# A change to a kernel

A Trainium2 kernel in raw Bass. Each change is traced through the code before it is run; then its result is given, and at the end why.

## The inputs

From the reference program:

~~~python
D_MODEL = 1024
BATCH = 1
SEQ = 1024
DEPTH = 2
N_HEADS = 16
HEAD_DIM = 64
ROPE_THETA = 10000.0
RMS_EPS = 1e-6
NEG_INF = -1e30
BIG = 1e30
NSA_KV_GROUPS = 2
CMP_BLOCK = 32
CMP_STRIDE = 16
CMP_HIDDEN = 256
SEL_BLOCK = 64
SEL_TOP_N = 16
WINDOW = 512
NSA_Q_BLOCK = 32
DSA_KV_RANK = 256
IDX_HEADS = 8
IDX_DIM = 64
DSA_TOP_K_MAX = 256
DSA_Q_BLOCK = 128
D_FF = 2816
CONV_WIDTH = 3
NSA_Q_W = N_HEADS * HEAD_DIM
NSA_KV_W = NSA_KV_GROUPS * HEAD_DIM
NSA_IN_W = NSA_Q_W + 6 * NSA_KV_W + 3 * N_HEADS
DSA_IN_W = N_HEADS * HEAD_DIM + DSA_KV_RANK + IDX_HEADS * IDX_DIM + IDX_DIM + IDX_HEADS
N_NSA = (DEPTH + 1) // 2
N_DSA = DEPTH // 2
kernel_name = "hybrid_nsa_dsa_convffn_trunk"
_drawn_inputs = setup_inputs
def setup_inputs(seed: int = 0) -> dict:
    key = jax.random.key(seed)
    ks = jax.random.split(key, 20)
    dh = HEAD_DIM
    def nrm(k, shape, scale):
        return jax.random.normal(k, shape, dtype=jnp.float32) * scale
    return {
        "x": nrm(ks[0], (BATCH, SEQ, D_MODEL), 1.0),
        "norm_g": 1.0 + nrm(ks[1], (DEPTH, 4, D_MODEL), 0.02),
        "nsa_w_in": nrm(ks[2], (N_NSA, D_MODEL, NSA_IN_W), D_MODEL ** -0.5),
        "nsa_cmp_pe_k": nrm(ks[3], (N_NSA, CMP_BLOCK, dh), 0.1),
        "nsa_cmp_w1_k": nrm(ks[4], (N_NSA, CMP_BLOCK * dh, CMP_HIDDEN), (CMP_BLOCK * dh) ** -0.5),
        "nsa_cmp_w2_k": nrm(ks[5], (N_NSA, CMP_HIDDEN, dh), CMP_HIDDEN ** -0.5),
        "nsa_cmp_pe_v": nrm(ks[6], (N_NSA, CMP_BLOCK, dh), 0.1),
        "nsa_cmp_w1_v": nrm(ks[7], (N_NSA, CMP_BLOCK * dh, CMP_HIDDEN), (CMP_BLOCK * dh) ** -0.5),
        "nsa_cmp_w2_v": nrm(ks[8], (N_NSA, CMP_HIDDEN, dh), CMP_HIDDEN ** -0.5),
        "nsa_w_out": nrm(ks[9], (N_NSA, N_HEADS * dh, D_MODEL), (N_HEADS * dh) ** -0.5),
        "dsa_w_in": nrm(ks[10], (N_DSA, D_MODEL, DSA_IN_W), D_MODEL ** -0.5),
        "dsa_kv_norm": 1.0 + nrm(ks[11], (N_DSA, DSA_KV_RANK), 0.02),
        "dsa_w_uk": nrm(ks[12], (N_DSA, DSA_KV_RANK, dh), DSA_KV_RANK ** -0.5),
        "dsa_w_uv": nrm(ks[13], (N_DSA, DSA_KV_RANK, dh), DSA_KV_RANK ** -0.5),
        "dsa_w_out": nrm(ks[14], (N_DSA, N_HEADS * dh, D_MODEL), (N_HEADS * dh) ** -0.5),
        "ffn_w_up": nrm(ks[15], (DEPTH, D_MODEL, 2 * D_FF), D_MODEL ** -0.5),
        "ffn_conv_w": nrm(ks[16], (DEPTH, CONV_WIDTH, 2 * D_FF), CONV_WIDTH ** -0.5),
        "ffn_conv_b": nrm(ks[17], (DEPTH, 2 * D_FF), 0.02),
        "ffn_w_down": nrm(ks[18], (DEPTH, D_FF, D_MODEL), D_FF ** -0.5),
    }
def setup_inputs(seed=0):
    import zlib
    import numpy as np
    out = dict(_drawn_inputs(seed))
    spreads = {}
    factors = {'nsa_cmp_pe_k': 2.682, 'dsa_kv_norm': 4.97}
    for name, (base, spread) in spreads.items():
        noise = np.random.default_rng([zlib.crc32(name.encode()), seed]).standard_normal(out[name].shape)
        drawn = base * np.exp(spread * noise) if base else spread * noise
        out[name] = __import__('jax').numpy.asarray(drawn.astype(out[name].dtype))
    for name, factor in factors.items():
        out[name] = (out[name] * factor).astype(out[name].dtype)
    return out
~~~

## The kernel

This version passes the check below. Parts that the changes do not touch are left out, as marked.

~~~python
import concourse.bass as bass
from concourse import mybir
from collections import namedtuple
from contextlib import ExitStack
F32 = mybir.dt.float32
F32R = mybir.dt.float32r
BF16 = mybir.dt.bfloat16
I32 = mybir.dt.int32
I16 = mybir.dt.int16
U16 = mybir.dt.uint16
ALU = mybir.AluOpType
ACT = mybir.ActivationFunctionType
# ... lines 13 to 31 left out
class WeightPlan:
# ... lines 33 to 46 left out
    def loop(self, slots, count, free, done):
        period = len(slots)
        infos = []
        for b, (raw, split) in enumerate(slots):
# ... lines 51 to 55 left out
            before = sum(1 for c in same_raw if c <= b)
# ... lines 57 to 108 left out
class AttentionPlan:
# ... lines 110 to 122 left out
    def step(self, us):
        if us >= self.begin[-1]:
            return self.NU + int((us - self.begin[-1]) / 1.5)
        return max(sum(b <= us for b in self.begin) - 1, 0)
    def place_peaks(self):
# ... lines 128 to 134 left out
        self.first_peaks = sum(p.r == 0 for p in self.peaks)
# ... lines 136 to 155 left out
        self.total = {r: sum(p.r <= r for p in self.peaks) for r in range(ROUNDS)}
        cmp_peaks = "cmp" in self.kinds
        self.extra = {r: (2 * (r + 1) if cmp_peaks else 0) + sum(hf for _, hf in self.order[:r + 1])
# ... lines 159 to 182 left out
def trunk(nc, A, out):
    ctx = ExitStack()
    with ctx:
        def semaphore(name):
# ... lines 187 to 208 left out
        N = {}
# ... lines 210 to 219 left out
        for name in ("COS", "SIN"):
# ... lines 221 to 225 left out
        for name, shape, dt in (
                ("QF", [P, HALF], F32),
                ("ROT", [P, HALF], F32), ("VT", [P, 2, HALF], F32),
# ... lines 229 to 295 left out
        for name, shape, dt in (
                ("COS", [P, T], F32), ("SIN", [P, T], F32), ("QS", [P, 2, 2, IQ], F32R),
                ("QF", [P, IQ], F32), ("ROT", [P, IQ], F32), ("KIH", [P, T], F32R),
# ... lines 299 to 320 left out
        PS = ctx.enter_context(nc.psum_tensor("PS", [P, 8, HALF], F32))
        def bank(b):
            return PS[:, b, :]
# ... lines 324 to 333 left out
        k0_mm = semaphore("k0_mm")
# ... lines 335 to 353 left out
        L0["kv"] = [plan.one(n % 2, n % 3, (k0_mm, 2 * n + 2)) for n in range(7)]
# ... lines 355 to 374 left out
        def load(sp, info, src, shape=None, it=0):
# ... lines 376 to 381 left out
        def split(pool, info, it=0, after=False):
# ... lines 383 to 389 left out
            nc.gpsimd.tensor_tensor(TOUCH[:, :], WR[:, r, 0:1], WR[:, r, 0:1], ALU.mult)
            nc.gpsimd.tensor_scalar(WH[:, s, :], WR[:, r, :], 1.0, 0.0, ALU.mult,
# ... lines 392 to 435 left out
        n_sq, n_acc, n_sum, n_root, n_rec, n_y, n_x, n_h, n_hh, n_hl = (
            [semaphore(f"n_{what}{hf}") for hf in range(2)]
            for what in ("sq", "acc", "sum", "root", "rec", "y", "x", "h", "hh", "hl"))
# ... lines 439 to 497 left out
        def post_apply_dve(dve, site, hf, d0, d1):
# ... lines 499 to 501 left out
            for x in range(d0, d1 + 1):
                if x < d1:
                    y = Y[b - 1][:, x, tokens(hf)]
                    nc.vector.scalar_tensor_tensor(
                        out=y, in0=y, scalar=g_col(*gains[site, "post"], x), in1=RT[b][:, hf, :],
                        op0=ALU.mult, op1=ALU.mult).then_inc(n_y[hf], 1)
# ... lines 508 to 512 left out
        def pre_apply_dve(dve, site, hf, dt):
# ... lines 514 to 516 left out
            nc.vector.scalar_tensor_tensor(
                out=SQ[b][:, 2 + dt % 3, :], in0=XT[b][:, dt, tokens(hf)],
                scalar=g_col(*gains[site, "pre"], dt), in1=RT[b][:, hf, :], op0=ALU.mult,
                op1=ALU.mult).then_inc(n_h[hf], 1)
# ... lines 521 to 549 left out
        def first_norm_dve(dve):
            for hf in range(2):
                reciprocal_dve(dve, 0, "pre", hf)
                for dt in range(DT):
                    nc.vector.scalar_tensor_tensor(
                        out=SQ[0][:, hf, dt, :], in0=XT[0][:, dt, tokens(hf)],
                        scalar=g_col(0, 0, dt), in1=RT[0][:, hf, :], op0=ALU.mult,
                        op1=ALU.mult).then_inc(n_h[hf], 1)
# ... lines 558 to 570 left out
        a_rot, a_t1, a_t2, a_qf, a_qhi, a_qlo, a_ready, a_pk, a_md, a_mc, a_me, a_ex, a_pv, a_ov = (
            semaphore("a_" + x) for x in ("rot", "t1", "t2", "qf", "qhi", "qlo", "ready", "pk", "md",
                                          "mc", "me", "ex", "pv", "ov"))
        a_rc, a_rr, a_tm, a_tt, a_hh, a_hl, a_zero = (
            semaphore("a_" + x) for x in ("rc", "rr", "tm", "tt", "hh", "hl", "zero"))
# ... lines 576 to 578 left out
        class Layer:
            def __init__(self, n, B, ns, infos, keys, group):
# ... lines 581 to 583 left out
                self.B, self.ns, self.infos, self.keys, self.group = B, ns, infos, keys, group
                before = plans[:n]
                nb = sum(x.nb for x in before)
# ... lines 587 to 590 left out
                self.qk0 = sum(x.NU for x in before)
                self.pk0 = sum(len(x.ring) for x in before)
                self.md0 = sum(len(x.peaks) for x in before)
                self.mc0 = sum(x.extra[ROUNDS - 1] for x in before)
# ... lines 595 to 597 left out
                self.rc0 = sum(ROUNDS * x.nb for x in before if x.nb > 1)
                self.tt0 = sum(ROUNDS * (x.nb - 1) for x in before)
                self.hl0 = ROUNDS * n
                self.slot0 = [80 * n * len(range(x, ROUNDS, 3)) for x in range(3)]
                self.chain0 = [80 * sum(len(range(x, ROUNDS * p.nb, s)) for p, s in zip(before, (3, 2)))
# ... lines 603 to 614 left out
        def rotate_act(dst, src, scale=1.0):
# ... lines 616 to 681 left out
        def peak_pe(pe, a, y, x):
# ... lines 683 to 691 left out
            else:
                k0, w = peak_keys(a, p)
                KA = a.B[a.keys[p.kind][0]]
# ... lines 695 to 720 left out
        def scores_pe(pe, a, u):
# ... lines 722 to 739 left out
            else:
                dst = both_parts(PS[:, u % 3, :], n)
                KA, KB = (B[x] for x in a.keys[n.kind][0:2])
                keys = slice(n.kb * P, (n.kb + 1) * P)
# ... lines 744 to 752 left out
                nc.tensor.matmul(dst, KA[:, g, keys], both_heads(a, WH, n), start=True, stop=False)
                last = nc.tensor.matmul(dst, KB[:, g, keys], both_heads(a, WL, n),
# ... lines 755 to 761 left out
        def values_pe(pe, a, u):
# ... lines 763 to 771 left out
            else:
                if n.first and n.g >= 2:
                    pe.wait_ge(a_ov, a.ov0 + n.g - 1)
                V = B[a.keys[n.kind][2]]
# ... lines 776 to 903 left out
        def sums_dve(dve, a, rb):
# ... lines 905 to 914 left out
            nc.vector.tensor_tensor(R5, R4, a.B["G4"][:, hf, gate:gate + 4:3, :],
                                    ALU.mult).then_inc(a_rr, 1)
        def apply_dve(dve, a, rb):
# ... lines 918 to 924 left out
            nc.vector.tensor_tensor(T if b == 0 else TMP, a.B["OP"][:, slot, :], a.B["RB"][:, slot, :],
                                    ALU.mult).then_inc(a_tm, 1)
# ... lines 927 to 1200 left out
        def convolve_dve(dve, n, g, t):
# ... lines 1202 to 1207 left out
            nc.vector.scalar_tensor_tensor(
                out=C, in0=B["U"][:, vg, 1:1 + HALF], scalar=tap(n, 1, ch, vg), in1=C,
                op0=ALU.mult, op1=ALU.add).then_inc(f.ce, 1)
            dve.wait_ge(f.ce, q + 1)
            nc.vector.scalar_tensor_tensor(
                out=C, in0=B["U"][:, vg, 0:HALF], scalar=tap(n, 0, ch, vg), in1=C,
                op0=ALU.mult, op1=ALU.add).then_inc(f.cv, 1)
            if ffn_place(g) + t + 3 < TILES:
                low_split_dve(dve, ffn_tile(n, ffn_place(g) + t + 3))
        def hidden_dve(dve, n, g, c):
            gg, B = GROUPS * n + g, FF[n]
            dve.wait_ge(f.gl, 2 * gg + c + 1)
            nc.vector.tensor_tensor(B["CV"][:, c, :], B["CV"][:, c, :], B["CG"][:, c, :],
                                    ALU.mult).then_inc(f.mu, 1)
# ... lines 1222 to 1419 left out
        def outputs_dve(dve):
# ... lines 1421 to 1423 left out
            for x in range(8):
# ... lines 1425 to 1427 left out
                nc.vector.scalar_tensor_tensor(out=XO[:, x, :], in0=bank(4 + x % 3),
                                               scalar=RT[2][:, 0, t:t + 1], in1=XO[:, x, :],
                                               op0=ALU.mult, op1=ALU.add).then_inc(xo_ev[0], 1)
# ... lines 1431 to 1450 left out
        sem0 = {name: semaphore("k0_" + name) for name in (
            "trig", "consts", "zero", "ev", "rope", "rh", "rl", "vtr", "vdone", "gs", "gex", "xf", "xh", "xl",
            "gelu", "gh", "gl", "c2", "c2ev", "w2", "w2h", "w2l", "chain")}
        KEY_TILES = {2: ("KSA", "KSB"), 4: ("KWA", "KWB")}
# ... lines 1455 to 1461 left out
        def prep0_sp(sp):
            S = sem0
            for j in range(2, 7):
                load(sp, L0["kv"][j], columns("nsa_w_in", kv_columns(j)), DT)
            sp.wait_ge(saved, 16)
            for hf in range(2):
                normalized(sp, hf, 0)
            for dst, src in ((N["COS"][:, :], "c_cos"), (N["SIN"][:, :], "c_sin")):
                sp.dma_start(dst, A[src]).then_inc(S["trig"], 16)
            for dst, src in ((N["IDB"][:, :].bitcast(U16), "c_identb"),
                             (N["MZ"][:, 0:P].bitcast(U16), "c_win"),
                             (N["MZ"][:, 4 * P:5 * P].bitcast(U16), "c_tri"),
                             (N["CMPM"][:, :, 0:DH].bitcast(U16), "c_cmp"),
                             (N["CMPM"][:, :, DH:2 * DH].bitcast(U16), "c_cmp")):
                sp.dma_start(dst, A[src]).then_inc(S["consts"], 16)
            for kv, name in enumerate(("nsa_cmp_w2_k", "nsa_cmp_w2_v")):
                sp.dma_start(N["W2F"][:, kv, :, :],
                             A[name][0].rearrange("(a p) d -> p a d", p=P)).then_inc(S["w2"], 16)
            for kv, name in enumerate(("nsa_cmp_w1_k", "nsa_cmp_w1_v")):
                src = A[name][0].rearrange("(s p) n -> p s n", p=P)
                for j in range(4):
                    load(sp, L0["w1"][4 * kv + j], src[:, 4 * j:4 * j + 4, :], 4)
                load(sp, L0["q"][kv], nsa_q(kv), DT)
            for m in range(PAIRS):
                if m + 2 < PAIRS:
                    load(sp, L0["q"][m + 2], nsa_q(m + 2), DT)
                for k in (2 * m, 2 * m + 1):
                    if k == 10:
                        load_queries_sp(sp, A0, 0)
                    if k == 14:
                        rows_sp(sp, A0, 0)
                    save_queries_sp(sp, A0, k, N["QHQ"][:, k % 2, :], N["QLQ"][:, k % 2, :])
                    if k == 6:
                        sp.wait_ge(S["vdone"], 4)
                        sp.dma_start(gate_save.rearrange("g (f t) -> g f t", f=2),
                                     N["VT"][80:128, :, :]).then_inc(S["gs"], 16)
                        sp.wait_ge(S["gs"], 16)
                        sp.dma_start(gate_save.rearrange("(h b) t -> h b t", b=3)[:, 0, 0:31],
                                     N["ONB"][0:NH, DH:DH + 31]).then_inc(S["gs"], 16)
                    if k == 7:
                        sp.wait_ge(S["gs"], 32)
                        for hf in range(2):
                            sp.dma_start(N["G4"][:, hf, :, :],
                                         gate_save[:, tokens(hf)].rearrange("g (p j) -> p g j", j=4)
                                         ).then_inc(S["gs"], 16)
                    if k in (12, 14):
                        load_queries_sp(sp, A0, k // 2 - 5)
        def prep0_pool(pool):
            a = A0
            for x in L0["kv"] + L0["w1"][0:4] + L0["q"][0:1] + L0["w1"][4:8] + L0["q"][1:2]:
                split(pool, x)
            for k in range(ROUNDS):
                pool.wait_ge(a_rot, a.q0 + k + 1)
                rot = N["ROTQ"][:, k % 2, :]
                nc.gpsimd.tensor_tensor(rot, rot, N["SIN"][:, tokens(k % 2)],
                                        ALU.mult).then_inc(a_t2, 1)
                if k % 2 and k // 2 + 2 < PAIRS:
                    split(pool, L0["q"][k // 2 + 2])
                if k in (13, 14):
                    rows_zero_pool(pool, a, k - 13)
        def block_high(q):
            x = (N["XH"][:, 0], N["XH"][:, 1], N["XH2"][:, :])[q % 3]
            return x.rearrange("p s g d -> p (s g d)")
        def block_low(q):
            x = (N["XL"][:, 0], N["XL"][:, 1], N["XL2"][:, :])[q % 3]
            return x.rearrange("p s g d -> p (s g d)")
        def block_raw(q):
            return N["XF"][:, q % 2].rearrange("p s g d -> p (s g d)")
        def prep0_pe(pe):
            S, a = sem0, A0
            def value_transposes(v):
                j = {0: 3, 1: 5}[v // 2]
                pe.wait_ge(S["ev"], 2 * j + v % 2 + 1)
                if v >= 2:
                    pe.wait_ge(S["gex"], v - 1)
                for blk in range(4):
                    last = nc.tensor.transpose(PS[:, 4 + v % 2, blk * P:(blk + 1) * P],
                                               N["VT"][:, v % 2, blk * P:(blk + 1) * P], IDENT[:, :])
                last.then_inc(S["vtr"], 1)
            for u in range(14):
                j, hf = FIRST_HALVES[u] if u < 4 else (u // 2, u % 2)
                pe.wait_ge(w_split, L0["kv"][j]["n"] + 1)
# ... lines 1544 to 1549 stand in the diff
                if u >= 2 and (u - 2) // 2 in VAL_TILES:
                    value_transposes(2 * VAL_TILES[(u - 2) // 2] + u % 2)
            for q in range(8):
                kv, j = q // 4, q % 4
                info = L0["w1"][q]
                if q == 4:
                    for k in range(2):
                        project_queries_pe(pe, a, k, 6 + k)
                pe.wait_ge(w_split, info["n"] + 1)
                pe.wait_ge(S["xl"], q + 1)
                if j == 0:
                    pe.wait_ge(S["ev"], 12 + 2 * kv)
                for st in range(4):
                    for ht in range(2):
                        c = st * 256 + ht * P
                        s = slice(st * P, (st + 1) * P)
                        last = product(PS[:, 2 - 2 * kv + ht, 0:P], WH[:, info["split"], c:c + P],
                                       WL[:, info["split"], c:c + P],
                                       block_high(q)[:, s], block_low(q)[:, s],
                                       j == 0 and st == 0, j == 3 and st == 3)
                last.then_inc(c_mm, 1)
            pe.wait_ge(S["gex"], 4)
            def compress(kv):
                pe.wait_ge(S["w2l"], 1)
                pe.wait_ge(S["gl"], kv + 1)
                GH, GL = N["GH"], N["GL"]
                for ht in range(2):
                    if kv == 0:
                        last = product(PS[:, 4, 0:P],
                                       N["W2H"][:, 0, ht, :, :].rearrange("p a d -> p (a d)"),
                                       N["W2L"][:, 0, ht, :, :].rearrange("p a d -> p (a d)"),
                                       GH[:, ht, :], GL[:, ht, :], ht == 0, ht == 1)
                    else:
                        last = product(PS[:, 5, 0:DH], GH[:, ht, :], GL[:, ht, :],
                                       N["W2H"][:, 1, ht, 0, :], N["W2L"][:, 1, ht, 0, :],
                                       ht == 0, ht == 1)
                last.then_inc(S["c2"], 1)
            compress(0)
            for k in range(2, ROUNDS):
                pe.wait_ge(a_t1, a.q0 + k - 1)
                project_queries_pe(pe, a, k, 6 + k % 2)
                if k == 3:
                    compress(1)
                if k in EARLY_PEAKS:
                    if k == 12:
                        pe.wait_ge(a_ready, a.ready)
                        pe.wait_ge(S["rl"], 5)
                        pe.wait_ge(S["rh"], 9)
                    early_peaks_pe(pe, a, *EARLY_PEAKS[k])
        def prep0_act(act):
            S, a = sem0, A0
            act.wait_ge(saved, 16)
            for hf in range(2):
                normalized(act, hf, 0)
            act.wait_ge(S["zero"], 1)
            def high(q):
                act.wait_ge(S["xf"], q + 1)
                if q >= 3:
                    act.wait_ge(c_mm, q - 2)
                if q == 2:
                    act.wait_ge(S["rh"], 8)
                    act.wait_ge(S["rl"], 4)
                nc.scalar.activation(block_high(q), block_raw(q), ACT.Copy).then_inc(S["xh"], 1)
            keys = 0
            for u in range(15):
                if u == 12:
                    high(0)
                if u == 13:
                    high(1)
                    high(2)
                if u < 14:
                    j, hf = u // 2, u % 2
                    act.wait_ge(k0_mm, u + 1)
                    src = bank(u % 4)
                    tok = slice(hf * HALF, (hf + 1) * HALF)
                    if j < 2:
                        for g in range(2):
                            nc.scalar.activation(N["KC2"][0:64, j, g, tok], src[64 * g:64 * g + 64, :],
                                                 ACT.Copy)
                            o = 1 - hf
                            last = nc.scalar.activation(
                                N["KC2"][64:128, j, g, hf * HALF - hf:(hf + 1) * HALF - 1],
                                src[64 * g:64 * g + 64, o:HALF], ACT.Copy)
# ... lines 1633 to 1641 stand in the diff
                        nc.scalar.activation(KA[0:64, 0, tok], N["QF"][0:64, :], ACT.Copy)
                        nc.scalar.activation(KB[64:128, 1, tok], N["QF"][64:128, :],
                                             ACT.Copy).then_inc(S["rh"], 1)
                        nc.scalar.activation(KB[64:128, 0, tok], N["QF"][0:64, :], ACT.Copy)
                        nc.scalar.activation(KA[0:64, 1, tok], N["QF"][64:128, :],
                                             ACT.Copy).then_inc(S["rh"], 1)
                        keys += 1
                    elif j in VAL_TILES:
                        v = 2 * VAL_TILES[j] + hf
                        if v >= 2:
                            act.wait_ge(S["vtr"], v - 1)
                        nc.scalar.activation(N["VT"][:, v % 2, :], src, ACT.Copy).then_inc(S["ev"], 1)
                    else:
                        act.wait_ge(S["vtr"], 3 + hf)
                        nc.scalar.activation(N["VT"][64:128, hf, :], src[64:128, :], ACT.Exp,
                                             scale=-1.0).then_inc(S["ev"], 1)
                if u >= 2 and (u - 2) // 2 in VAL_TILES:
                    j, hf = (u - 2) // 2, u % 2
                    v = 2 * VAL_TILES[j] + hf
                    act.wait_ge(S["vtr"], v + 1)
                    blocks = bank(4 + v % 2)
                    V = N["VS"] if j == 3 else N["VW"]
                    nc.scalar.activation(V[:, :, 4 * hf:4 * hf + 4, 0:DH],
                                         blocks.rearrange("p (b g d) -> p g b d", b=4, g=2),
                                         ACT.Copy).then_inc(S["gex"], 1)
            act.wait_ge(S["w2"], 32)
            for half in range(2):
                last = nc.scalar.activation(N["W2H"][:, :, :, half, :], N["W2F"][:, :, :, :], ACT.Copy)
            last.then_inc(S["w2h"], 1)
            GF = N["W2F"][:, :, :, :].rearrange("p v a d -> p (v a d)").rearrange("p (a n) -> p a n", a=2)
            def gelu(kv):
                act.wait_ge(c_mm, 4 * kv + 4)
                if kv == 0:
                    act.wait_ge(S["w2l"], 1)
                if kv == 1:
                    act.wait_ge(S["c2"], 1)
                nc.scalar.activation(GF, PS[:, 2 - 2 * kv:4 - 2 * kv, 0:P],
                                     ACT.Gelu_apprx_tanh).then_inc(S["gelu"], 1)
                act.wait_ge(S["gelu"], kv + 1)
                nc.scalar.activation(N["GH"][:, :, :], GF, ACT.Copy).then_inc(S["gh"], 1)
            def rotated(k):
                act.wait_ge(proj, a.q0 + k + 1)
                if k == 0:
                    act.wait_ge(S["xf"], 8)
                if k >= 2:
                    act.wait_ge(a_qf, a.q0 + k - 1)
                rotate_act(N["ROTQ"][:, k % 2, :], bank(6 + k % 2), 0.125).then_inc(a_rot, 1)
            for q in range(3, 6):
                high(q)
            gelu(0)
            high(6)
            for k in range(2):
                rotated(k)
            high(7)
            gelu(1)
            act.wait_ge(S["rl"], 4)
            act.wait_ge(S["rh"], 8)
            nc.scalar.activation(N["QF"][:, 0:P], PS[:, 4, 0:P], ACT.Copy)
            rotate_act(N["ROT"][:, 0:P], PS[:, 4, 0:P]).then_inc(S["c2ev"], 1)
            act.wait_ge(S["rope"], 5)
            keys = N["QF"][:, 0:P].rearrange("p (g n) -> p g n", g=2)
            nc.scalar.activation(N["KCA"][0:64, :, DH:2 * DH], keys[0:64], ACT.Copy)
            nc.scalar.activation(N["KCB"][64:128, :, DH:2 * DH], keys[64:128],
                                 ACT.Copy).then_inc(S["rh"], 1)
            for k in range(1, ROUNDS + 1):
                if 2 <= k < ROUNDS:
                    rotated(k)
                if k == ROUNDS - 1:
                    rows_act(act, a, a.plan.first_peaks, 0)
                if k >= 1:
                    act.wait_ge(a_qf, a.q0 + k)
                    if k >= 3:
                        act.wait_ge(a_saved[(k - 1) % 2], a.saved0 + 32 * ((k - 1) // 2))
                    nc.scalar.activation(N["QHQ"][:, (k - 1) % 2, :], N["QFQ"][:, (k - 1) % 2, :],
                                         ACT.Copy).then_inc(a_qhi, 1)
                if k == 5:
                    act.wait_ge(S["c2"], 2)
                    for g in range(2):
                        src = PS[64 * g:64 * g + 64, 5, 0:DH]
                        nc.scalar.activation(N["VC"][0:64, g, 0:DH], src, ACT.Copy)
                        last = nc.scalar.activation(N["VC"][64:128, g, DH:2 * DH], src, ACT.Copy)
                    last.then_inc(a_ready, 1)
        def prep0_dve(dve):
            S, a = sem0, A0
            dve.wait_ge(saved, 16)
            for hf in range(2):
                normalized(dve, hf, 0)
            nc.vector.memset(N["XF"][:, :, :, :, :], 0.0)
            nc.vector.memset(N["MZ"][:, P:4 * P], 0.0)
            nc.vector.memset(N["ONB"][:, :], 0.0)
            nc.vector.memset(N["VC"][:, :, :], 0.0)
            nc.vector.memset(N["KCA"][:, :, :].bitcast(F32), 0.0)
            nc.vector.memset(N["KCB"][:, :, :].bitcast(F32), 0.0)
            nc.vector.memset(N["KSB"][0:64, :, :].bitcast(F32), 0.0)
            nc.vector.memset(N["KWB"][0:64, :, :].bitcast(F32), 0.0)
            nc.vector.memset(N["VS"][:, :, :, DH:P], 1.0)
            nc.vector.memset(N["VW"][:, :, :, DH:P], 1.0).then_inc(S["zero"], 1)
            dve.wait_ge(S["zero"], 1)
            nc.vector.memset(N["ONB"][0:64, 0:64], 1.0)
            nc.vector.memset(N["ONB"][64:128, 64:128], 1.0)
            nc.vector.memset(N["KSB"][0:1, :, :].bitcast(F32), -1.0)
            nc.vector.memset(N["KWB"][0:2, :, :].bitcast(F32), -1.0)
            nc.vector.memset(N["KCB"][0:3, :, DH:2 * DH].bitcast(F32), -1.0).then_inc(S["zero"], 1)
            dve.wait_ge(S["zero"], 2)
            nc.vector.memset(N["KWB"][0:1, :, :].bitcast(F32), 0.0)
            nc.vector.memset(N["KCB"][0:2, :, DH:2 * DH].bitcast(F32), 0.0).then_inc(S["zero"], 1)
            dve.wait_ge(S["zero"], 3)
            steps = [0]
            def link(instruction):
                instruction.then_inc(S["chain"], 1)
                steps[0] += 1
                dve.wait_ge(S["chain"], steps[0])
            keys = 0
            for u in range(15):
                if u < 14 and u // 2 in KEY_TILES:
# ... lines 1757 to 1765 stand in the diff
                    dve.wait_ge(S["rh"], 2 * keys + 1)
                    KA, KB = (N[x] for x in KEY_TILES[j])
                    nc.vector.tensor_tensor(KA[64:128, 0, tok], QF[0:64, :],
                                            KA[0:64, 0, tok].bitcast(F32), ALU.subtract)
                    last = nc.vector.tensor_tensor(KA[64:128, 1, tok], QF[64:128, :],
                                                   KB[64:128, 1, tok].bitcast(F32), ALU.subtract)
                    last.then_inc(S["rl"], 1)
                    keys += 1
            dve.wait_ge(S["ev"], 4)
            def block(q):
                kv, j = q // 4, q % 4
                pe_cols = COLS[:, PEK + 16 * kv + 4 * j:PEK + 16 * kv + 4 * j + 4]
                if q >= 2:
                    dve.wait_ge(S["xl"], q - 1)
                for g in range(2):
                    src = N["KC2"][:, kv, g, 8 * j:8 * j + 16 * NCMP].rearrange(
                        "p (n s) -> p s n", s=16)[:, 0:8:2, :]
                    last = nc.vector.tensor_tensor(N["XF"][:, q % 2, :, g, 0:NCMP], src,
                                                   pe_cols.unsqueeze(2).broadcast_to([P, 4, NCMP]),
                                                   ALU.add)
                last.then_inc(S["xf"], 1)
            def low(q):
                dve.wait_ge(S["xh"], q + 1)
                if q >= 3:
                    dve.wait_ge(c_mm, q - 2)
                nc.vector.tensor_tensor(block_low(q), block_raw(q), block_high(q).bitcast(F32),
                                        ALU.subtract).then_inc(S["xl"], 1)
            GF = N["W2F"][:, :, :, :].rearrange("p v a d -> p (v a d)").rearrange("p (a n) -> p a n", a=2)
            def gelu_low(kv):
                dve.wait_ge(S["gh"], kv + 1)
                nc.vector.tensor_tensor(N["GL"][:, :, :], GF, N["GH"][:, :, :].bitcast(F32),
                                        ALU.subtract).then_inc(S["gl"], 1)
            def turned(k):
                dve.wait_ge(a_rot, a.q0 + k + 1)
                if k >= 2:
                    dve.wait_ge(a_qlo, a.q0 + k - 1)
                nc.vector.scalar_tensor_tensor(out=N["QFQ"][:, k % 2, :], in0=bank(6 + k % 2),
                                               scalar=0.125, in1=N["COS"][:, tokens(k % 2)],
                                               op0=ALU.mult, op1=ALU.mult).then_inc(a_t1, 1)
            def summed_query(k):
                dve.wait_ge(a_t1, a.q0 + k + 1)
                dve.wait_ge(a_t2, a.q0 + k + 1)
                nc.vector.tensor_tensor(N["QFQ"][:, k % 2, :], N["QFQ"][:, k % 2, :],
                                        N["ROTQ"][:, k % 2, :], ALU.add).then_inc(a_qf, 1)
            block(0)
            block(1)
            for q in range(6):
                low(q)
                block(q + 2)
                if q == 2:
                    dve.wait_ge(S["w2h"], 1)
                    for half in range(2):
                        last = nc.vector.tensor_tensor(N["W2L"][:, :, :, half, :], N["W2F"][:, :, :, :],
                                                       N["W2H"][:, :, :, half, :].bitcast(F32),
                                                       ALU.subtract)
                    last.then_inc(S["w2l"], 1)
            gelu_low(0)
            low(6)
            turned(0)
            turned(1)
            low(7)
            summed_query(0)
            gelu_low(1)
            dve.wait_ge(S["c2ev"], 1)
            QF, ROT = (N[x][:, 0:P].rearrange("p (g n) -> p g n", g=2) for x in ("QF", "ROT"))
            cos, sin = (N[x][:, 31:31 + 63 * 16 + 1:16].unsqueeze(1).broadcast_to([P, 2, DH])
                        for x in ("COS", "SIN"))
            link(nc.vector.tensor_tensor(QF, QF, cos, ALU.mult))
            link(nc.vector.tensor_tensor(ROT, ROT, sin, ALU.mult))
            nc.vector.tensor_tensor(QF, QF, ROT, ALU.add).then_inc(S["rope"], 1)
            dve.wait_ge(S["rope"], 5)
            dve.wait_ge(S["rh"], 9)
            nc.vector.tensor_tensor(N["KCA"][64:128, :, DH:2 * DH], QF[64:128],
                                    N["KCB"][64:128, :, DH:2 * DH].bitcast(F32),
                                    ALU.subtract).then_inc(S["rl"], 1)
            for k in range(1, ROUNDS + 1):
                if k == 11:
                    dve.wait_ge(S["gs"], 64)
                    dve.wait_ge(S["consts"], 80)
                    dve.wait_ge(c_mm, 8)
# ... lines 1846 to 1859 left out
                if 3 <= k < 7:
# ... lines 1861 to 1863 left out
                    link(nc.vector.tensor_scalar(gate, gate, 1.0, None, ALU.add))
# ... lines 1865 to 1867 left out
        sem1 = {name: semaphore("k1_" + name) for name in (
            "consts", "wkv", "ev", "rope", "rh", "rl", "vtr", "vdone", "sq", "sum", "root", "cn",
# ... lines 1870 to 1879 left out
        QUERY, TURNED = M["QF"][:, 0:HALF], M["ROT"][:, 0:HALF]
# ... lines 1881 to 1893 left out
        def late_queries_pool(pool, m):
# ... lines 1895 to 1899 left out
            nc.gpsimd.tensor_tensor(value, value, M["LC"][:, :], ALU.mult).then_inc(a_t1, 1)
            nc.gpsimd.tensor_tensor(turned, turned, M["LS"][:, :], ALU.mult).then_inc(a_t2, 1)
# ... lines 1902 to 1928 left out
        def prep1_sp(sp):
# ... lines 1930 to 1934 left out
            for dst, src in ((M["COS"][:, :], A["c_cos"][:, 0:T]), (M["SIN"][:, :], A["c_sin"][:, 0:T]),
# ... lines 1936 to 1969 left out
        def prep1_pool(pool):
# ... lines 1971 to 1974 left out
            for m in range(PAIRS):
                pool.wait_ge(S["turn0"], 64 * (m + 1))
                nc.gpsimd.tensor_tensor(QUERY, QUERY, M["COS"][:, 0:HALF], ALU.mult).then_inc(a_t1, 1)
                nc.gpsimd.tensor_tensor(TURNED, TURNED, M["SIN"][:, 0:HALF], ALU.mult).then_inc(a_t2, 1)
# ... lines 1979 to 2005 left out
        def prep1_pe(pe):
# ... lines 2007 to 2012 left out
            def sums():
                pe.wait_ge(S["sq"], 4)
                for hf in range(2):
# ... lines 2016 to 2018 left out
                    last.then_inc(S["sum"], 1)
# ... lines 2020 to 2036 left out
            def scores(j, n0, n1):
                pe.wait_ge(S["rl"], (3, 4, 7, 8)[j])
                for n in range(n0, n1):
# ... lines 2040 to 2043 left out
                    for c in range((i + 4) // 4):
                        w = min(4, i + 1 - 4 * c) * P
                        q = M["QS"][:, j % 2, h, (i - 2) * P:(i - 1) * P]
                        keys = slice(c * HALF, c * HALF + w)
                        nc.tensor.matmul(PS[:, b0 + c, 0:w], q, M["KIH"][:, keys], start=True, stop=False)
                        last = nc.tensor.matmul(PS[:, b0 + c, 0:w], q, M["KIL"][:, keys], start=False,
# ... lines 2050 to 2095 left out
        def prep1_act(act):
            S, a = sem1, A1
            QF, ROT = M["QF"], M["ROT"]
            def turn(c, src, w, scale=1.0):
                if c:
                    act.wait_ge(S["rope"], c)
                rotate_act(ROT[:, 0:w], src, scale).then_inc(S["rot"], 1)
# ... lines 2103 to 2105 left out
            def index_high(j, c):
                act.wait_ge(S["rope"], c + 1)
                if j >= 2:
                    act.wait_ge(S["sc"], 12 * (j - 1))
                nc.scalar.activation(M["QS"][0:64, j % 2, 0, :], QF[0:64, :], ACT.Copy)
                nc.scalar.activation(M["QS"][64:128, j % 2, 1, :], QF[64:128, :],
                                     ACT.Copy).then_inc(S["rh"], 1)
# ... lines 2113 to 2126 left out
            def latent_high(hf):
                act.wait_ge(S["rope"], 5 + hf)
                tok = tokens(hf)
                nc.scalar.activation(M["KDA"][0:64, 0, tok], QF[0:64, 0:HALF], ACT.Copy)
                nc.scalar.activation(M["KDB"][64:128, 0, tok], QF[0:64, 0:HALF],
                                     ACT.Copy).then_inc(S["rh"], 1)
# ... lines 2133 to 2141 left out
            for x, (j, hf) in enumerate(LATENT_UNITS):
# ... lines 2143 to 2152 left out
                if x in (4, 7):
                    hf = 0 if x == 4 else 1
                    act.wait_ge(S["rope"], hf + 1)
                    for half in range(2):
                        last = nc.scalar.activation(M["KIH"][64 * half:64 * half + 64, tokens(hf)],
                                                    QF[64:128, 0:HALF], ACT.Copy)
                    last.then_inc(S["rh"], 1)
                if x == 6:
                    for hf in range(2):
                        act.wait_ge(S["sum"], hf + 1)
# ... lines 2163 to 2246 left out
        def threshold_bits(dve, source, bits, before):
            S, CNT, CAND, KT = sem1, M["CNT"], M["CAND"], PS[:, 0, 0:6]
            link1(dve, nc.vector.tensor_tensor(KT, M["KK"][:, :], M["TMUL"][:, :], ALU.mult))
# ... lines 2250 to 2252 left out
            for bit in range(bits):
# ... lines 2254 to 2263 left out
                step = nc.vector.scalar_tensor_tensor(out=dst[:, :], in0=M["PRED"][:, :],
                                                      scalar=float(1 << x), in1=PS[:, 1, 0:6],
                                                      op0=ALU.mult, op1=ALU.add)
# ... lines 2267 to 2271 left out
        def mask_dve(dve, i, piece):
# ... lines 2273 to 2280 left out
            if piece == 1:
                nc.vector.tensor_scalar(M["NEED"][:, k:k + 1], M["CNT"][:, k:k + 1], -1.0, float(TOPK),
                                        ALU.mult, ALU.add)
                link1(dve, nc.vector.tensor_tensor_scan(rank, equal, equal, 0.0, ALU.add, ALU.max))
            if piece == 2:
                link1(dve, nc.vector.scalar_tensor_tensor(out=equal, in0=rank,
                                                          scalar=M["NEED"][:, k:k + 1], in1=equal,
                                                          op0=ALU.is_gt, op1=ALU.mult))
# ... lines 2289 to 2291 left out
        def prep1_dve(dve):
            S = sem1
            QF, ROT = M["QF"], M["ROT"]
            def rope(c, src, w, tok, scale=1.0):
                if c:
                    dve.wait_ge(S["rh"], c)
                    dve.wait_ge(S["rl"], c)
                dve.wait_ge(S["rot"], c + 1)
                nc.vector.scalar_tensor_tensor(out=QF[:, 0:w], in0=src, scalar=scale, in1=M["COS"][:, tok],
                                               op0=ALU.mult, op1=ALU.mult).then_inc(S["t1"], 1)
                link1(dve, nc.vector.tensor_tensor(ROT[:, 0:w], ROT[:, 0:w], M["SIN"][:, tok], ALU.mult))
                nc.vector.tensor_tensor(QF[:, 0:w], QF[:, 0:w], ROT[:, 0:w], ALU.add).then_inc(S["rope"], 1)
            def index_rope(j, c):
                rope(c, index_bank(), IQ, slice(T - IQ, T), 0.125)
            def index_low(j, c):
                dve.wait_ge(S["rh"], c + 1)
                QS = M["QS"]
                nc.vector.tensor_tensor(QS[64:128, j % 2, 0, :], QF[0:64, :],
                                        QS[0:64, j % 2, 0, :].bitcast(F32), ALU.subtract)
                nc.vector.tensor_tensor(QS[0:64, j % 2, 1, :], QF[64:128, :],
                                        QS[64:128, j % 2, 1, :].bitcast(F32),
                                        ALU.subtract).then_inc(S["rl"], 1)
            def latent_low(hf):
                dve.wait_ge(S["rh"], 5 + hf)
                tok = tokens(hf)
                nc.vector.tensor_tensor(M["KDA"][64:128, 0, tok], QF[0:64, 0:HALF],
                                        M["KDA"][0:64, 0, tok].bitcast(F32),
                                        ALU.subtract).then_inc(S["rl"], 1)
            def accumulate(j, n):
# ... lines 2321 to 2325 left out
                nc.vector.scalar_tensor_tensor(
                    out=tile_of("Z", i), in0=M["R"][:, n % 2, 0:(i + 1) * P],
                    scalar=M["WI"][:, i, 2 * j + h:2 * j + h + 1], in1=tile_of("Z", i), op0=ALU.mult,
# ... lines 2329 to 2349 left out
            for hf in range(2):
                tok = tokens(hf)
                rope(hf, bank((2, 1)[hf]), HALF, tok)
                dve.wait_ge(S["rh"], hf + 1)
                for half in range(2):
                    last = nc.vector.tensor_tensor(M["KIL"][64 * half:64 * half + 64, tok],
                                                   QF[64:128, 0:HALF], M["KIH"][64:128, tok].bitcast(F32),
                                                   ALU.subtract)
                last.then_inc(S["rl"], 1)
            for hf in range(2):
                dve.wait_ge(S["vtr"], hf + 1)
                nc.vector.tensor_scalar(M["WI"][:, 4 * hf:4 * hf + 4, :],
                                        bank(4 + hf).rearrange("p (b n) -> p b n", b=4)[:, :, 120:128],
                                        8.0 ** -0.5, None, ALU.mult).then_inc(S["vdone"], 1)
# ... lines 2364 to 2368 left out
            for c in range(2):
                last = nc.vector.scalar_tensor_tensor(
                    out=M["C"][:, c, :], in0=M["C"][:, c, :], scalar=COLS[:, KVN + c:KVN + c + 1],
                    in1=M["E1"][:, :], op0=ALU.mult, op1=ALU.mult)
# ... lines 2373 to 2387 left out
            for n in range(12):
                accumulate(1, n)
                if n == 0:
                    rope(4, bank(4), HALF, tokens(0))
                if n == 2:
                    latent_low(0)
                if n == 3:
                    rope(5, bank(5), HALF, tokens(1))
# ... lines 2396 to 2416 left out
            nc.vector.tensor_scalar(SG[:, :], POS[:, :], 2.0, -1.0, ALU.mult, ALU.add)
            link1(dve, nc.vector.tensor_tensor(KK[:, :], POS[:, :], M["KMUL"][:, :], ALU.mult))
            nc.vector.tensor_tensor(KK[:, :], KK[:, :], M["KCON"][:, :], ALU.add)
            for i in range(2, QT):
                last = nc.vector.tensor_scalar(tile_of("Z", i), tile_of("Z", i), SG[:, i - 2:i - 1], None,
                                               ALU.mult)
# ... lines 2423 to 2432 left out
            for i in range(2, QT):
                a, b = i * (i + 1) // 2 - 3, (i + 1) * (i + 2) // 2 - 3
                last = nc.vector.scalar_tensor_tensor(
                    out=M["LO"][:, a:b, :], in0=M["HI"][:, a:b, :], scalar=M["TA"][:, i - 2:i - 1],
                    in1=halves[:, a:b, :, 0], op0=ALU.is_equal, op1=ALU.mult)
# ... lines 2438 to 2445 left out
            link1(dve, nc.vector.tensor_tensor(M["THV"][:, :], THR[:, 0, :].bitcast(F32), SG[:, :], ALU.mult))
# ... lines 2447 to 2622 left out
    tok = np.arange(T).reshape(QT, P)
# ... lines 2624 to 2650 left out
~~~

## The check

Each version is built for the chip and then run in the instruction-level simulator with its race detector on. The run must end, and the outputs must be finite and agree with the reference within bounds. A version can fail by a data race, a semaphore race, a deadlock, NaN or inf, wrong values, a read of memory that it has not written, or a refusal by the build. The simulator fills memory that was never written with NaN and refuses most reads of bytes that still belong to an earlier tile.

## Change 1, to the kernel above

~~~diff
--- before.py
+++ after.py
@@ -1544,6 +1544,8 @@
                 normalized(pe, hf, 0)
                 if u >= 4:
                     pe.wait_ge(S["ev"], u - 3)
+                    if (u - 4) // 2 in KEY_TILES:
+                        pe.wait_ge(S["rope"], sum(x // 2 in KEY_TILES for x in range(u - 3)))
                 last = project(bank((2 * j + hf) % 4), L0["kv"][j], hf)
                 if u >= 4 or HALVES_DONE[u]:
                     last.then_inc(k0_mm, 1 if u >= 4 else HALVES_DONE[u])
@@ -1633,9 +1635,7 @@
                         last.then_inc(S["ev"], 1)
                     elif j in KEY_TILES:
                         if keys >= 1:
-                            act.wait_ge(S["rl"], keys)
-                            act.wait_ge(S["rh"], 2 * keys)
-                        nc.scalar.activation(N["QF"][:, :], src, ACT.Copy)
+                            act.wait_ge(S["rope"], keys)
                         rotate_act(N["ROT"], src).then_inc(S["ev"], 1)
                         act.wait_ge(S["rope"], keys + 1)
                         KA, KB = (N[x] for x in KEY_TILES[j])
@@ -1757,9 +1757,13 @@
                     j, hf = u // 2, u % 2
                     tok = slice(hf * HALF, (hf + 1) * HALF)
                     dve.wait_ge(S["trig"], 32)
+                    dve.wait_ge(k0_mm, u + 1)
+                    if keys:
+                        dve.wait_ge(S["rh"], 2 * keys)
+                        dve.wait_ge(S["rl"], keys)
+                    QF, ROT = N["QF"], N["ROT"]
+                    link(nc.vector.tensor_tensor(QF[:, :], bank(u % 4), N["COS"][:, tok], ALU.mult))
                     dve.wait_ge(S["ev"], u + 1)
-                    QF, ROT = N["QF"], N["ROT"]
-                    link(nc.vector.tensor_tensor(QF[:, :], QF[:, :], N["COS"][:, tok], ALU.mult))
                     link(nc.vector.tensor_tensor(ROT[:, :], ROT[:, :], N["SIN"][:, tok], ALU.mult))
                     nc.vector.tensor_tensor(QF[:, :], QF[:, :], ROT[:, :], ALU.add).then_inc(S["rope"], 1)
                     dve.wait_ge(S["rope"], keys + 1)
~~~

### Trace

1. The hunks, in order.
   - PE, units u ≥ 4: adds a wait on `S["rope"]` before `project` overwrites `bank(u % 4)`.
   - ACT, key tiles: drops the `rl` and `rh` waits and the PSUM copy into `N["QF"]`. It adds `act.wait_ge(S["rope"], keys)` before `rotate_act(N["ROT"], src)`.
   - DVE: waits on `k0_mm`, and on `rh` and `rl` when `keys` is nonzero. It then computes QF from `bank(u % 4)` times COS, with the `ev` wait moved below that instruction.

2. PE count: does it cover the unit whose bank is being reused? `KEY_TILES` is {2, 4}, so the wait applies at u = 8, 9, 12, 13.
   - u = 8: `range(5)` contains key unit 4, so the wait is 1.
   - u = 9: units 4 and 5, wait 2.
   - u = 12: units 4, 5 and 8, wait 3.
   - u = 13: wait 4.

   Those are the rope counts of units 4, 5, 8 and 9, which used banks 0, 1, 0, 1. Rope follows the `link` that completes the bank read, so the new DVE read is ordered before the PE overwrite. The older `pe.wait_ge(S["ev"], u - 3)` covers the ACT read.

3. QF reuse: the removed ACT waits protected QF from being overwritten. At unit 5, keys = 1, DVE waits for `rh` 2 and `rl` 1. `rh` 2 follows all four ACT copies out of QF for unit 4, and `rl` 1 follows the last DVE subtraction. At unit 8, keys = 2, the waits are 4 and 2; at unit 9 they are 6 and 3. QF is safe.

4. ROT reuse: ACT at unit 5 waits for rope 1, which the add increments after reading ROT. Units 8 and 9 wait for 2 and 3. DVE's SIN multiply still waits for `ev` u+1, so it reads finished ROT data. ROT is safe too.

5. Does a cycle exist? For unit 4, PE supplies `k0_mm` 5, DVE multiplies, ACT rotates and raises `ev` 5. DVE raises rope 1, ACT raises `rh` to 2, and DVE raises `rl` to 1. PE at u = 8 needs rope 1, which depends on nothing later. Unit 9 needs `k0_mm` 10; PE at u = 9 needs rope 2 from unit 5. No cycle appears.

6. Is the new operand legal? The DVE instruction has one PSUM input, SBUF COS and an SBUF output, all fp32 and starting at partition 0. The PSUM page's limit of one PSUM tensor input for VectorE is met. The COS read follows `dve.wait_ge(S["trig"], 32)`. QF is wholly written by this multiply before any read of it. Its later reuse in compression still waits for `rl` 4 and `rh` 8 in `prep0_act`.

7. Are the two readers of the bank ordered against each other? At unit 4, ACT does `act.wait_ge(k0_mm, u + 1)` with value 5 and then `rotate_act(N["ROT"], src)`, where `src = bank(u % 4)`, bank 0. DVE does `dve.wait_ge(k0_mm, u + 1)`, also 5, and reads `bank(u % 4)`, the same bank 0. Its `dve.wait_ge(S["ev"], u + 1)` comes after that read. The `trig` wait says nothing about ACT, and `keys` is 0.

   So nothing orders the ACT read of bank 0 with the DVE read of it. Both cover the same partition quadrants. The Trainium skill's PSUM page says ScalarE and VectorE accessing one bank and quadrant at once is a collision, reads against reads included, and that hardware does not arbitrate.

8. Does a later wait close it? At unit 5, ACT has rope 1 and `k0_mm` 6, while DVE has `k0_mm` 6, `rh` 2 and `rl` 1. All of them concern unit 4 or PE, so bank 1 has the same unordered pair. Units 8 and 9 repeat it. In the old text both bank reads were on ACT, and DVE touched only SBUF. By contrast, `turned` waits for `a_rot` before reading `bank(6 + k % 2)`, and `rope` in `prep1_dve` waits for `rot` before reading its source.

9. Weighing: values, counts, buffer reuse and progress hold on the printed lines. The body of `rotate_act` is left out, but its source argument is that bank. The one fault is the unordered ACT and DVE access to the same PSUM bank, first at unit 4, bank 0. The remaining doubt is whether the detector counts two reads as a bank conflict. The forecast is a PSUM bank conflict reported as a data race.

Verdict before the run: it fails with a data race (chance of passing: 24 in 100).

### Result

The version failed with a data race.

~~~text
PsumBankConflict: PSUM bank conflict (core 0): DVE READ(PS) and the earlier Activation READ(PS) both use PSUM bank 0, partitions 0-31, and nothing orders them: the earlier instruction is Activation instruction #60 and engine DVE is only synchronized with Activation instructions through #46.
Prior Instruction I-2398 : ACT Activation out=[dt.float32@n_ROT_set+16384:[[512, 32], [1, 512]]] in=[dt.float32@PS_set:[[4096, 32], [1, 512]], 0, 1, 0] func=ActivationFunctionType.Copy 
Current Instruction I-8463 : DVE TensorTensor wait:S[k0_mm]>=5 out=[dt.float32@n_QF_set:[[512, 128], [1, 512]]] in=[dt.float32@PS_set:[[4096, 128], [1, 512]], dt.float32@n_COS_set:[[1040, 128], [1, 512]]] op=AluOpType.mult  update:S[k0_chain]++1
~~~

## Trying a fix

Step 7 found it: Activation #60 is a `rotate_act` copy into ROT, I-8463 the COS multiply behind `k0_mm` >= 5, both on bank 0. DVE needs `ev` u + 1 before that multiply; in the shared loop body, this also mends step 8's units.

~~~diff
--- before.py
+++ after.py
@@ -1763,6 +1763,6 @@
                         dve.wait_ge(S["rl"], keys)
                     QF, ROT = N["QF"], N["ROT"]
+                    dve.wait_ge(S["ev"], u + 1)
                     link(nc.vector.tensor_tensor(QF[:, :], bank(u % 4), N["COS"][:, tok], ALU.mult))
-                    dve.wait_ge(S["ev"], u + 1)
                     link(nc.vector.tensor_tensor(ROT[:, :], ROT[:, :], N["SIN"][:, tok], ALU.mult))
                     nc.vector.tensor_tensor(QF[:, :], QF[:, :], ROT[:, :], ALU.add).then_inc(S["rope"], 1)
~~~

ACT raises `ev` to u + 1 on the rotation that reads the bank, so the DVE read now follows it. The new wait adds no cycle: ACT raises `ev` 5 before it waits for rope 1, and at unit 5 it raises `rh` 2 beforehand. PE still waits for rope before reusing banks 0 and 1. The remaining risk is a later hazard over QF or ROT that the first stop hid; the counts in steps 3 and 4 speak against it. Chance of passing: 93 in 100.

The patched version passed the check.

The run confirms that with `ev` ahead of the multiply units 4, 5, 8 and 9 pass; the patched version was not run on a chip. The patch cures the fault and keeps DVE's direct bank read. It gives up the overlap of rotation and COS multiply, and leaves the `k0_mm` wait implied by `ev`. The try rests on the left-out body of `rotate_act`: the instruction that carries the `ev` increment has to complete after all of the rotation's bank reads, which the passing check bears out. One slip: "at unit 5 it raises `rh` 2 beforehand"; ACT raises it in unit 4's pass.

## Why change 1 failed

The deciding rule is the PSUM page's, in the Trainium skill: two engines may not access one bank and quadrant at once, a ScalarE read against a VectorE read included. Before change 1, ACT alone read the bank in these lines, and DVE multiplied the SBUF copy in QF after `ev`.

On a chip. The page reports error status 1004 and mostly wrong data for colliding reads, so a run in which the two reads overlap could end in that error with wrong data (this kernel on a chip: not run).

The trace in hindsight. The trace's forecast was right, and step 7 decided it by noting that the `ev` wait comes after the DVE read. Recounted, step 2's rope waits of 1, 2, 3 and 4 at u = 8, 9, 12 and 13 hold, as do step 3's `rh` 2, 4, 6 and `rl` 1, 2, 3. Step 9's doubt, whether the detector counts two reads as a conflict, is settled: it does. Step 7 took the rotation's read from its `src` argument with the body of `rotate_act` left out; the message confirms that read. The failing run stopped before the conflicts that step 8 expects at units 5, 8 and 9; the patched version orders those pairs too.

To carry over. When a change moves a PSUM read to a second engine while the first still reads the same bank and partition quadrant, check that a semaphore orders the two readers with each other: a shared wait on the producing matmul does not, and read against read still collides.
